# A change to a kernel

A Trainium2 kernel in Tile. Each change is traced through the code before it is run; then its result is given, and at the end why.

## The inputs

From the reference program:

~~~python
D_MODEL = 1024
BATCH = 1
SEQ = 512
DEPTH = 1
N_HEADS = 8
HEAD_DIM = 64
V_DIM = 2 * HEAD_DIM
QK_WIDTH = N_HEADS * 2 * HEAD_DIM
D_ATTN = N_HEADS * V_DIM
Q_BLOCK = 128
ROPE_THETA = 10000.0
D_RNN = D_MODEL
N_RNN_BLOCKS = 8
RNN_BLOCK = D_RNN // N_RNN_BLOCKS
CONV_WIDTH = 4
LRU_C = 8.0
D_FF = 4 * D_MODEL
N_BRANCH = 2
IN_COLS = 2 * D_RNN + 2 * QK_WIDTH + D_ATTN + N_BRANCH * D_MODEL
N_MOD = 6
NORM_EPS = 1e-6
kernel_name = "hybrid_rglru_diffattn_gated_block"
_first_inputs = setup_inputs
~~~

The reference program's inputs, by name, type and shape:

~~~text
x: float32 [1, 512, 1024]
c: float32 [1, 1024]
positions: int32 [1, 512]
w_ada: float32 [1, 1024, 6144]
b_ada: float32 [1, 6144]
w_in: float32 [1, 1024, 7168]
conv_w: float32 [1, 4, 1024]
conv_b: float32 [1, 1024]
rglru_wa: float32 [1, 8, 128, 128]
rglru_ba: float32 [1, 1024]
rglru_wx: float32 [1, 8, 128, 128]
rglru_bx: float32 [1, 1024]
rglru_lambda: float32 [1, 1024]
q_norm_gain: float32 [1, 64]
k_norm_gain: float32 [1, 64]
lambda_q1: float32 [1, 64]
lambda_k1: float32 [1, 64]
lambda_q2: float32 [1, 64]
lambda_k2: float32 [1, 64]
subln_gain: float32 [1, 128]
w_proj_rnn: float32 [1, 1024, 1024]
w_proj_attn: float32 [1, 1024, 1024]
w_out: float32 [1, 1024, 1024]
w_ff1: float32 [1, 1024, 4096]
w_ff2: float32 [1, 4096, 1024]
~~~

## The kernel

This version passes the check below.

~~~python
import math
import numpy as np
import concourse.bass as bass
import concourse.tile as tile
from concourse import mybir
from concourse.masks import make_identity, make_causal_mask
F32 = mybir.dt.float32
F32R = mybir.dt.float32r
BF16 = mybir.dt.bfloat16
I32 = mybir.dt.int32
AF = mybir.ActivationFunctionType
ALU = mybir.AluOpType
AX = mybir.AxisListType
P = 128
S = 512
D = 1024
KC = D // P
TB = S // P
NH = 8
EPS = 1e-6
LAM_INIT = 0.8 - 0.6 * math.exp(-0.3 * 0)
PLAN = ("g0/s0 s1/g1 g2/g3 s2/s3/q1 s4 g4 t1/s5 g5/s6 q2 s7 v1 g6/t2 p0/g7/p1 p2/p3/q3 p4/p5/p6/t3/"
        "p7/m0/m1 m2/m3/m4/m5/m6 m7")
UNITS = [4.25, 5.25, 6.0, 6.75, 5.75, 5.25, 1.75, 5.5]
STEPS = 14
OUT_AT = 2
QT0 = 1
ADA = (2, 4)
HP = 130
TABLES = 4
DV0, DV1 = (0,), (0,)
NWARM, NWARM2 = 2, 1
RSQRT_MAGIC = 0x5F3759DF
V_CW, V_CB, V_BA, V_BX, V_LAM, V_BADA, V_SUB = 0, 32, 40, 48, 56, 64, 112
N_VEC = 113
def build(tc, out, x, xT_in, c, pos, vecs, reps, ada, w_xr, w_xr7, w_qk, w_v, w_gr, w_gm, w_lru,
          w_pr, w_pa, w_out, w_ff1, w_ff2):
    nc = tc.nc
    from contextlib import ExitStack
    with ExitStack() as es:
        const = es.enter_context(tc.tile_pool(name="const", bufs=1))
        wpool = es.enter_context(tc.tile_pool(name="w", bufs=3))
        big = es.enter_context(tc.tile_pool(name="big", bufs=1))
        tmp = es.enter_context(tc.tile_pool(name="tmp", bufs=1))
        psum = es.enter_context(tc.tile_pool(name="ps", bufs=1, space=bass.MemoryType.PSUM))
        mix_es = ExitStack()
        mix = mix_es.enter_context(tc.tile_pool(name="mix", bufs=1))
        B_Q, B_Y, B_M, B_H, B_V, B_T, B_A, B_R = 12, 24, 8, 16, 8, 4, 6, 5
        def slot(tag, bufs, name, dt=F32):
            return (big if tag in "mh" else mix).tile([P, S], dt, name=name, tag=tag, bufs=bufs)
        def t_(name, dt=F32, tag="t"):
            return (tmp if tag == "t" else mix).tile([P, S], dt, name=name, tag=tag,
                                                     bufs=dict(t=B_T, a=B_A, r=B_R)[tag])
        def tiny(name, n, dt=F32):
            return tmp.tile([P, n], dt, name=name, tag=f"s{n}", bufs=4 if n >= 32 else 12)
        def bank(name, tag="mm", bufs=4, dt=F32):
            return psum.tile([P, S], dt, name=name, tag=tag, bufs=bufs)
        def rsqrt(dst, src, n, mul, eps, name):
            eng = nc.vector
            v = tiny(name + "v", n)
            eng.tensor_scalar(v, src, mul, eps, op0=ALU.mult, op1=ALU.add)
            y = tiny(name + "y0", n, I32)
            eng.tensor_scalar(y, v.bitcast(I32), -0.5, float(RSQRT_MAGIC), op0=ALU.mult, op1=ALU.add)
            y = y.bitcast(F32)
            for it in range(3):
                a = tiny(f"{name}a{it}", n)
                eng.tensor_tensor(a, y, y, op=ALU.mult)
                b = tiny(f"{name}b{it}", n)
                y2 = dst if it == 2 else tiny(f"{name}y{it + 1}", n)
                eng.scalar_tensor_tensor(b, a, -0.5, v, op0=ALU.mult, op1=ALU.mult)
                eng.scalar_tensor_tensor(y2, b, 1.5, y, op0=ALU.add, op1=ALU.mult)
                y = y2
        def after(later, earlier):
            tc.add_manual_dep(later.ins, earlier.ins.name,
                              mybir.DependencyInfo(mybir.DependencyClass.NoSync, mybir.DependencyReason.DATA),
                              reason="activation tables")
        def f32(t):
            return t.bitcast(F32)
        n_unit = [0]
        last_wh = [None]
        def load_w(src, n=1024):
            u = n_unit[0]
            n_unit[0] += 1
            w = wpool.tile([P, 1024], F32, name=f"w{u}", tag="w", bufs=3)
            nc.sync.dma_start(w[:, :n], src)
            wh = wpool.tile([P, 1024], F32R, name=f"wh{u}", tag="wh", bufs=2)
            wl = wpool.tile([P, 1024], F32R, name=f"wl{u}", tag="wl", bufs=2)
            with tc.high_priority(HP):
                i_w = nc.scalar.copy(wh[:, :n], w[:, :n])
                nc.vector.tensor_tensor(wl[:, :n], w[:, :n], f32(wh)[:, :n], op=ALU.subtract)
            last_wh[0] = i_w
            return wh, wl
        def mm3(ps, lh, ll, rh, rl, first, last, more=False):
            nc.tensor.matmul(ps, lh, rh, start=first, stop=False, skip_group_check=more)
            nc.tensor.matmul(ps, lh, rl, start=False, stop=False, skip_group_check=more)
            nc.tensor.matmul(ps, ll, rh, start=False, stop=last, skip_group_check=more)
        def project(src, act, name):
            wh, wl = load_w(src)
            ps = bank(name)
            for k in range(KC):
                c0 = slice(k * P, (k + 1) * P)
                mm3(ps, wh[:, c0], wl[:, c0], act[k][0], act[k][1], k == 0, k == KC - 1)
            return ps
        def split_l(dst, src, h):
            return nc.vector.tensor_tensor(dst, src, f32(h), op=ALU.subtract)
        c_sb = [t_(f"c_sb{i}") for i in range(2)]
        for i in range(2):
            nc.sync.dma_start(c_sb[i][0:1, :], c[:, i * S:(i + 1) * S])
        xt = [[slot("y", B_Y, f"x{i}_{j}") for j in range(2)] for i in range(TB)]
        for i in range(TB):
            for j in range(2):
                nc.sync.dma_start(xt[i][j], x[i][:, j * S:(j + 1) * S])
        vec = const.tile([P, N_VEC], F32, name="vec")
        nc.sync.dma_start(vec, vecs)
        ones = const.tile([P, P], F32, name="ones")
        nc.vector.memset(ones, 1.0)
        eps_t = const.tile([P, 1], F32, name="eps_t")
        nc.vector.memset(eps_t, EPS)
        ident = const.tile([P, P], F32, name="ident")
        make_identity(nc, ident)
        mask = const.tile([P, S], BF16, name="mask")
        nc.vector.memset(mask, 0.0)
        make_causal_mask(nc, mask[:, S - P:], 1e30)
        cb = const.tile([P, D], F32, name="cb")
        for i in range(2):
            pc = bank(f"pc{i}")
            nc.tensor.matmul(pc, ones[0:1, :], c_sb[i][0:1, :], start=True, stop=True)
            last_silu = nc.scalar.activation(cb[:, i * S:(i + 1) * S], pc, AF.Silu)
        warm = tiny("warm", 1)
        after(nc.scalar.activation(warm, eps_t, AF.Sqrt), last_silu)
        bada = const.tile([P, 48], F32, name="bada")
        nc.vector.tensor_copy(bada, vec[:, V_BADA:V_BADA + 48])
        for j in (1, 4):
            nc.vector.tensor_scalar(bada[:, j * 8:j * 8 + 8], vec[:, V_BADA + j * 8:V_BADA + j * 8 + 8],
                                    1.0, None, op0=ALU.add)
        mod = const.tile([P, 48], F32, name="mod")
        def ada_chunk(j, k):
            col = j * 8 + k
            w = wpool.tile([P, D], F32, name=f"ada{col}", tag="w", bufs=3)
            nc.sync.dma_start(w, ada[j, k])
            nc.vector.tensor_tensor_reduce(w, w, cb, 1.0, bada[:, col:col + 1], op0=ALU.mult,
                                           op1=ALU.add, accum_out=mod[:, col:col + 1])
        def ada_halves(j, k, prev=None):
            col = j * 8 + k
            start = bada[:, col:col + 1]
            for i in range(2):
                w = slot("q", B_Q, f"ada{col}_{i}")
                cols = slice(i * S, (i + 1) * S)
                nc.sync.dma_start(w, ada[j, k][:, cols])
                end = mod[:, col:col + 1] if i else tiny(f"adah{col}", 1)
                i_ = nc.vector.tensor_tensor_reduce(w, w, cb[:, cols], 1.0, start, op0=ALU.mult,
                                                    op1=ALU.add, accum_out=end)
                start = end
                if prev is not None:
                    after(i_, prev)
        def mcol(j, k):
            return mod[:, j * 8 + k:j * 8 + k + 1]
        ss = const.tile([P, TB], F32, name="ss")
        ssj = const.tile([P, TB, 2], F32, name="ssj")
        for i in range(TB):
            for j in range(2):
                if j == 0:
                    nc.scalar.activation(t_(f"sqx{i}_{j}"), xt[i][j], AF.Square, accum_out=ssj[:, i, j:j + 1])
                else:
                    nc.vector.tensor_tensor_reduce(t_(f"sqx{i}_{j}", tag="a"), xt[i][j], xt[i][j], 1.0, 0.0,
                                                   op0=ALU.mult, op1=ALU.add, accum_out=ssj[:, i, j:j + 1])
        ada_halves(1, 0)
        def warm_pe(i, prev=None):
            m = nc.tensor.matmul(bank(f"warm{i}", "o", 1), ones, xt[TB - 1][1], start=True, stop=True)
            if prev is not None:
                after(m, prev)
        for i in range(NWARM):
            warm_pe(i)
        nc.vector.tensor_tensor(ss, ssj[:, :, 0], ssj[:, :, 1], op=ALU.add)
        rs = const.tile([P, TB], F32, name="rs")
        rv, ry, ra = (tiny(f"rx{i}", TB) for i in range(3))
        nc.vector.tensor_scalar(rv, ss, 1.0 / D, EPS, op0=ALU.mult, op1=ALU.add)
        nc.scalar.activation(ry, ss, AF.Sqrt, bias=eps_t, scale=1.0 / D)
        nc.vector.reciprocal(ry, ry)
        nc.vector.tensor_tensor(ra, ry, ry, op=ALU.mult)
        nc.vector.scalar_tensor_tensor(ra, ra, -0.5, rv, op0=ALU.mult, op1=ALU.mult)
        nc.vector.scalar_tensor_tensor(rs, ra, 1.5, ry, op0=ALU.add, op1=ALU.mult)
        def bcast_cols(src, name, *where):
            dg = t_(name + "d")
            nc.vector.tensor_tensor(dg.rearrange("p (a b) -> p a b", b=P),
                                    ident[:, None, :].to_broadcast([P, TB, P]),
                                    src[:, :, None].to_broadcast([P, TB, P]), op=ALU.mult)
            pb = bank(name, *where)
            nc.tensor.matmul(pb, ones, dg, start=True, stop=True)
            return pb
        def scale_x(j, cols, dve, p_act=None):
            last = None
            for i in range(TB):
                t = xt[i][j][:, cols]
                if i in dve:
                    last = nc.vector.tensor_scalar(t, t, rs[:, i:i + 1], None, op0=ALU.mult)
                else:
                    i_ = nc.scalar.activation(t, t, AF.Copy, scale=rs[:, i:i + 1])
                    if p_act is not None:
                        after(i_, p_act)
            return last
        first_dve = scale_x(0, slice(0, P), (0, 2))
        ada_halves(0, 0, first_dve)
        NK = 7
        xr_ps = [bank(f"xr{n}", *(("mm", 4) if n < 4 else ("sc", 2) if n < 6 else ("o", 1))) for n in range(NK)]
        h = []
        tables_after, split0 = [], []
        def first_chunk(k):
            if k:
                ada_halves(1, k, split0[0])
                ada_halves(0, k)
            w = load_w(w_xr[k], NK * P)
            pt = bank(f"xT{k}", "tp", 1)
            for i in range(TB):
                tr = nc.tensor.transpose(pt[:, i * P:(i + 1) * P], xt[i][k // 4][:, (k % 4) * P:(k % 4 + 1) * P], ident)
            if k == 0:
                for i in range(NWARM2):
                    warm_pe(NWARM + i, tr)
            hh = slot("h", B_H, f"hh{k}", F32R)
            i_ = nc.scalar.activation(hh, pt, AF.Identity, bias=mcol(0, k), scale=mcol(1, k))
            if k:
                after(i_, last_wh[0])
            f = t_(f"hf{k}")
            i_h = nc.scalar.activation(f, pt, AF.Identity, bias=mcol(0, k), scale=mcol(1, k))
            hl = slot("h", B_H, f"hl{k}", F32R)
            i_l = split_l(hl, f, hh)
            tables_after.append(i_h)
            split0.append(i_l)
            h.append((hh, hl))
            if k < 2:
                if k == 0:
                    scale_x(0, slice(P, 2 * P), DV0, i_h)
                scale_x(k, slice(2 * P if k == 0 else 0, S), DV1, i_h)
            return w
        nxt = first_chunk(0)
        rep = mix.tile([P, 6, 64], F32, name="rep", tag="a", bufs=B_A)
        nc.sync.dma_start(rep, reps)
        pos_i = const.tile([P, TB], I32, name="pos_i")
        nc.sync.dma_start(pos_i, pos)
        for k in range(KC):
            wh, wl = nxt
            if k + 1 < KC:
                nxt = first_chunk(k + 1)
            for n in range(NK):
                c0 = slice(n * P, (n + 1) * P)
                mm3(xr_ps[n], wh[:, c0], wl[:, c0], *h[k], k == 0, k == KC - 1)
        def vtiny(name, n=8):
            return const.tile([P, n], F32, name=name)
        lamv = vec[:, V_LAM:V_LAM + 8]
        ab = vtiny("sp_ab")
        after(nc.scalar.activation(ab, lamv, AF.Abs), tables_after[TABLES])
        ex = vtiny("sp_ex")
        nc.scalar.activation(ex, ab, AF.Exp, scale=-1.0)
        den = vtiny("sp_den")
        nc.vector.tensor_scalar(den, ex, 2.0, None, op0=ALU.add)
        nc.vector.reciprocal(den, den)
        sv = vtiny("sp_s")
        nc.vector.tensor_tensor(sv, ex, den, op=ALU.mult)
        sq = vtiny("sp_sq")
        nc.vector.tensor_tensor(sq, sv, sv, op=ALU.mult)
        pl = vtiny("sp_p")
        nc.vector.tensor_scalar(pl, sq, 1.0 / 15, None, op0=ALU.mult)
        for d in (13, 11, 9, 7, 5, 3):
            nc.vector.scalar_tensor_tensor(pl, pl, 1.0 / d, sq, op0=ALU.add, op1=ALU.mult)
        nc.vector.scalar_tensor_tensor(pl, pl, 1.0, sv, op0=ALU.add, op1=ALU.mult)
        mx = vtiny("sp_mx")
        after(nc.vector.tensor_scalar(mx, lamv, -4.0, 0.0, op0=ALU.mult, op1=ALU.max), split0[TABLES])
        sp4 = vtiny("sp4")
        nc.vector.scalar_tensor_tensor(sp4, pl, 8.0, mx, op0=ALU.mult, op1=ALU.add)
        lam2 = const.tile([P, 2], F32, name="lam2")
        for i in range(2):
            lj = t_(f"lj{i}")[:, :64]
            i_ = nc.vector.tensor_tensor_reduce(lj, rep[:, 2 + 2 * i], rep[:, 3 + 2 * i], 1.0, 0.0,
                                                op0=ALU.mult, op1=ALU.add, accum_out=lam2[:, i:i + 1])
            after(i_, split0[TABLES])
        lame = const.tile([P, 2], F32, name="lame")
        nc.scalar.activation(lame, lam2, AF.Exp)
        nlam = const.tile([P, 1], F32, name="nlam")
        nc.vector.tensor_tensor(nlam, lame[:, 1:2], lame[:, 0:1], op=ALU.subtract)
        nc.vector.tensor_scalar(nlam, nlam, -LAM_INIT, None, op0=ALU.add)
        sg = const.tile([P, 1], F32, name="sg")
        i_ = nc.vector.tensor_scalar(sg, vec[:, V_SUB:V_SUB + 1], 1.0 - LAM_INIT, None, op0=ALU.mult)
        inv_freq = (np.float32(10000.0) ** (-np.arange(0, 64, 2, dtype=np.float32) / np.float32(64))).astype(np.float32)
        posf = const.tile([P, TB], F32, name="posf")
        after(nc.vector.tensor_copy(posf, pos_i), split0[TABLES])
        R = [P, TB, 32]
        def rtile(name):
            return mix.tile(R, F32, name=name, tag="a", bufs=B_A)
        fr = rtile("fr")
        for i in range(32):
            nc.gpsimd.memset(fr[:, :, i:i + 1], float(inv_freq[i]))
        ang = rtile("ang")
        nc.vector.tensor_tensor(ang, fr, posf[:, :, None].to_broadcast(R), op=ALU.mult)
        kk = rtile("kk")
        big_c = 12582912.0
        nc.vector.tensor_scalar(kk, ang, 1.0 / (2 * math.pi), big_c, op0=ALU.mult, op1=ALU.add)
        nc.vector.tensor_scalar(kk, kk, -big_c, None, op0=ALU.add)
        rest = 2 * math.pi
        r2 = lambda t: t.rearrange("p a b -> p (a b)")
        for i, bits in enumerate((5, 13, 21, 45)):
            part = round(rest * 2.0 ** bits) / 2.0 ** bits if i < 3 else rest
            rest -= part
            nc.vector.scalar_tensor_tensor(r2(ang), r2(kk), -part, r2(ang), op0=ALU.mult, op1=ALU.add)
        PI = 3.1415925
        nc.vector.tensor_scalar(ang, ang, PI, -PI, op0=ALU.min, op1=ALU.max)
        half_pi = const.tile([P, 1], F32, name="half_pi")
        nc.vector.memset(half_pi, math.pi / 2)
        sn = rtile("sn")
        nc.scalar.activation(sn, ang, AF.Sin)
        nc.scalar.activation(ang, ang, AF.Abs)
        cs = rtile("cs")
        nc.scalar.activation(cs, ang, AF.Sin, bias=half_pi, scale=-1.0)
        ct = const.tile([P, TB, 2, 64], F32, name="ct")
        st = const.tile([P, TB, 2, 64], F32, name="st")
        gq = rtile("gq").rearrange("p a b -> p (a b)").rearrange("p (a b) -> p a b", b=64)
        nc.vector.tensor_scalar(gq[:, 0], rep[:, 0], -0.125, None, op0=ALU.mult)
        nc.vector.tensor_copy(gq[:, 1], rep[:, 1])
        for m in range(2):
            for hf in range(2):
                g_own = gq[:, m, hf * 32:hf * 32 + 32][:, None, :].to_broadcast(R)
                g_oth = gq[:, m, 32 - hf * 32:64 - hf * 32][:, None, :].to_broadcast(R)
                nc.vector.tensor_tensor(ct[:, :, m, hf * 32:hf * 32 + 32], cs, g_own, op=ALU.mult)
                nc.vector.tensor_tensor(st[:, :, m, hf * 32:hf * 32 + 32], sn, g_oth, op=ALU.mult)
            nc.vector.tensor_scalar(st[:, :, m, 0:32], st[:, :, m, 0:32], -1.0, None, op0=ALU.mult)
        sp8 = vtiny("sp8")
        nc.vector.tensor_scalar(sp8, sp4, -2.0, None, op0=ALU.mult)
        def evac_xr(n, ps):
            t = slot("m", B_M, f"xrs{n}")
            nc.scalar.copy(t, ps)
            return t
        def lru_weights():
            wg = []
            for j in range(2):
                w = wpool.tile([P, 1024], F32, name=f"wg{j}", tag="w", bufs=3)
                nc.sync.dma_start(w, w_lru[j])
                halves = []
                for i in range(2):
                    wh = slot("v", B_V, f"wgh{j}_{i}", F32R)
                    wl = slot("v", B_V, f"wgl{j}_{i}", F32R)
                    nc.scalar.copy(wh, w[:, i * S:(i + 1) * S])
                    split_l(wl, w[:, i * S:(i + 1) * S], wh)
                    halves.append((wh, wl))
                wg.append(halves)
            return wg
        vcol = lambda base, n: vec[:, base + n:base + n + 1]
        def conv(n):
            cw = lambda j: vec[:, V_CW + n * 4 + j:V_CW + n * 4 + j + 1]
            xc = slot("y", B_Y, f"xc{n}")
            nc.scalar.activation(xc, xr[n], AF.Identity, bias=vcol(V_CB, n), scale=cw(3))
            for sft in (1, 2, 3):
                nc.vector.scalar_tensor_tensor(xc[:, sft:], xr[n][:, :S - sft], cw(3 - sft), xc[:, sft:],
                                               op0=ALU.mult, op1=ALU.add)
            return xc
        def gates(n, xc, prev):
            xh = t_(f"xch{n}", F32R)
            nc.scalar.copy(xh, xc)
            xl = t_(f"xcl{n}", F32R)
            split_l(xl, xc, xh)
            c0 = slice(n % 4 * P, (n % 4 + 1) * P)
            pg = [bank(f"pg{j}_{n}", "sc", 2) for j in range(2)]
            for j in range(2):
                mm3(pg[j], wg[j][n // 4][0][:, c0], wg[j][n // 4][1][:, c0], xh, xl, True, True)
            r = slot("y", B_Y, f"r{n}")
            after(nc.scalar.activation(r, pg[0], AF.Sigmoid, bias=vcol(V_BA, n)), prev)
            ig = t_(f"ig{n}", tag="a")
            after(nc.scalar.activation(ig, pg[1], AF.Sigmoid, bias=vcol(V_BX, n)), prev)
            nc.vector.tensor_tensor(xc, ig, xc, op=ALU.mult)
            th = slot("m", B_M, f"th{n}")
            last = nc.scalar.activation(th, r, AF.Tanh, scale=sp4[:, n:n + 1])
            return r, xc, th, last
        def lru_sqrt(n, u, th, prev):
            i = nc.scalar.activation(th, th, AF.Sqrt)
            after(i, prev)
            nc.vector.tensor_tensor(u, u, th, op=ALU.mult)
            return i
        def lru_scan(n, a, u, prev):
            after(nc.scalar.activation(a, a, AF.Exp, scale=sp8[:, n:n + 1]), prev)
            nc.vector.scalar_tensor_tensor(u, a, 1.0, u, op0=ALU.add, op1=ALU.mult)
            nc.vector.tensor_tensor_scan(u, a, u, 0.0, op0=ALU.mult, op1=ALU.add)
            return u
        def gelu_block(n):
            ps = project(w_gr[n], h, f"gr{n}")
            g = slot("y", B_Y, f"gel{n}")
            return g, nc.scalar.activation(g, ps, AF.Gelu_apprx_tanh)
        def y_rnn(n, hs, g):
            nc.vector.tensor_tensor(hs, hs, g, op=ALU.mult)
            yh = slot("y", B_Y, f"yh{n}", F32R)
            nc.scalar.copy(yh, hs)
            yl = slot("y", B_Y, f"yl{n}", F32R)
            split_l(yl, hs, yh)
            return yh, yl
        def run(gen):
            while True:
                try:
                    next(gen)
                except StopIteration as e:
                    return e.value
        def token_major(srcs, name):
            pss = [bank(f"{name}{t}") for t in range(TB)]
            for u in range(4):
                wh, wl = load_w(srcs[u])
                for t in range(TB):
                    tc0 = slice(t * P, (t + 1) * P)
                    for k2 in range(2):
                        k = 2 * u + k2
                        c0 = slice(k2 * S, (k2 + 1) * S)
                        mm3(pss[t], h[k][0][:, tc0], h[k][1][:, tc0], wh[:, c0], wl[:, c0],
                            k == 0, k == KC - 1)
                yield
            return pss
        def v_half(hf):
            pss = yield from token_major(w_v[hf], f"v{hf}_")
            vs = []
            for t in range(TB):
                v = slot("v", B_V, f"vs{hf}_{t}")
                nc.scalar.copy(v, pss[t])
                vs.append(v)
            return vs
        def qk_quarter(qt):
            pss = yield from token_major(w_qk[qt], f"qk{qt}_")
            s2 = tiny(f"qs{qt}", 32)
            rot = []
            v4 = lambda t: t.rearrange("p (m g d) -> p m g d", m=2, g=4)
            g8 = lambda t: t.rearrange("p (a b) -> p a b", b=64)
            for t in range(TB):
                raw = t_(f"raw{qt}_{t}", tag="r")
                nc.scalar.copy(raw, pss[t])
                rot.append(raw)
            for t in range(TB):
                raw = rot[t]
                sqt = t_(f"qsq{qt}_{t}", tag="r")
                nc.scalar.activation(sqt, raw, AF.Square)
                nc.vector.tensor_reduce(s2[:, t * 8:t * 8 + 8], g8(sqt), axis=AX.X, op=ALU.add)
                r4, s4 = v4(raw), v4(sqt)
                for hf in range(2):
                    a, b = slice(hf * 32, hf * 32 + 32), slice(32 - hf * 32, 64 - hf * 32)
                    nc.vector.tensor_tensor(s4[:, :, :, a], r4[:, :, :, b],
                                            st[:, t, :, None, a].to_broadcast([P, 2, 4, 32]), op=ALU.mult)
                nc.vector.tensor_tensor(r4, r4, ct[:, t, :, None, :].to_broadcast([P, 2, 4, 64]), op=ALU.mult)
                nc.vector.tensor_tensor(raw, raw, sqt, op=ALU.add)
            rq = tiny(f"rq{qt}", 32)
            rsqrt(rq, s2, 32, 1.0 / 64, EPS, f"rq{qt}")
            for t in range(TB):
                nc.vector.tensor_tensor(g8(rot[t]), g8(rot[t]),
                                        rq[:, t * 8:t * 8 + 8, None].to_broadcast([P, 8, 64]), op=ALU.mult)
            return rot
        def qk_transpose(qt, rot):
            res = []
            half = [slice(0, 64), slice(64, 128)]
            for j in (0, 2, 1, 3):
                pt = bank(f"qT{qt}_{j}", "tp", 1)
                for t in range(TB):
                    nc.tensor.transpose(pt[:, t * P:(t + 1) * P], rot[t][:, j * P:(j + 1) * P], ident)
                th = t_(f"qh{qt}_{j}", F32R)
                nc.scalar.copy(th, pt)
                tl = t_(f"ql{qt}_{j}", F32R)
                split_l(tl, pt, th)
                for m in range(2):
                    if j < 2:
                        st_ = slot("q", B_Q, f"qs{qt}_{j}_{m}", F32R)
                        nc.sync.dma_start(f32(st_)[half[0]], f32(th)[half[m]])
                        nc.sync.dma_start(f32(st_)[half[1]], f32(tl)[half[m]])
                        res.append(st_)
                    else:
                        pair = []
                        for x_, nm_ in ((th, "kh"), (tl, "kl")):
                            st_ = slot("q", B_Q, f"{nm_}{qt}_{j}_{m}", F32R)
                            nc.sync.dma_start(f32(st_)[half[0]], f32(x_)[half[m]])
                            nc.sync.dma_start(f32(st_)[half[1]], f32(x_)[half[m]])
                            pair.append(st_)
                        res.append(pair)
            return [((res[0], res[1]), (res[2], res[3])), ((res[4], res[5]), (res[6], res[7]))]
        def att(name, dt=F32):
            return t_(name, dt, "a")
        def softmax_step(hd, q, k, i, rr):
            n = (i + 1) * P
            nn = max(n, 256)
            qc = slice(i * P, (i + 1) * P)
            sums = tiny(f"sm{hd}_{i}", 2)
            es_ = []
            ps = [bank(f"sc{hd}_{i}_{m}", "sc", 2) for m in range(2)]
            for m in range(2):
                for r in range(2):
                    nc.tensor.matmul(ps[m][:, :nn], q[m][:, qc], k[m][r][:, :nn], start=r == 0, stop=r == 1)
            for m in range(2):
                nm = tiny(f"nm{hd}_{i}_{m}", 1)
                e = att(f"e{hd}_{i}_{m}")
                nc.vector.tensor_tensor_reduce(e[:, :n], ps[m][:, :n], mask[:, S - n:], 1.0, 1e30,
                                               op0=ALU.add, op1=ALU.min, accum_out=nm)
                nc.scalar.activation(e[:, :n], e[:, :n], AF.Exp, bias=nm, scale=-1.0,
                                     accum_out=sums[:, m:m + 1])
                es_.append(e)
            rc = rr[:, 2 * i:2 * i + 2]
            nc.vector.reciprocal(rc, sums)
            cc = tiny(f"cc{hd}_{i}", 1)
            nc.vector.scalar_tensor_tensor(cc, sums[:, 0:1], nlam, rc[:, 1:2], op0=ALU.mult, op1=ALU.mult)
            nc.vector.scalar_tensor_tensor(es_[0][:, :n], es_[1][:, :n], cc, es_[0][:, :n],
                                           op0=ALU.mult, op1=ALU.add)
            return es_[0]
        def weights_t(hd, a, i):
            n = (i + 1) * P
            pt = bank(f"aT{hd}_{i}", "tp", 1)
            for j in range(i + 1):
                nc.tensor.transpose(pt[:, j * P:(j + 1) * P], a[:, j * P:(j + 1) * P], ident)
            aT = att(f"aTs{hd}_{i}")
            if i % 2:
                nc.scalar.copy(aT[:, :n], pt[:, :n])
            else:
                nc.vector.tensor_copy(aT[:, :n], pt[:, :n])
            return aT
        def value_step(aT, i, v, vc, po):
            n = (i + 1) * P
            for j in range(i + 1):
                nc.tensor.matmul(po[:, i * P:n], aT[:, j * P:(j + 1) * P], v[j][:, vc * P:(vc + 1) * P],
                                 start=(j == 0), stop=(j == i))
        def head_norm(hd, po, rr):
            o1 = t_(f"o1{hd}")
            os_ = tiny(f"os{hd}", 4)
            nc.scalar.copy(o1, po)
            osq = t_(f"osq{hd}")
            for t in range(TB):
                nc.scalar.activation(osq[:, t * P:(t + 1) * P], o1[:, t * P:(t + 1) * P], AF.Square,
                                     accum_out=os_[:, t:t + 1])
            r0 = rr[:, 0:8:2]
            o2 = tiny(f"o2{hd}", 4)
            nc.vector.tensor_tensor(o2, r0, r0, op=ALU.mult)
            nc.vector.tensor_tensor(o2, o2, os_, op=ALU.mult)
            orr = tiny(f"or{hd}", 4)
            rsqrt(orr, o2, 4, 1.0 / P, EPS, f"or{hd}")
            nc.vector.tensor_tensor(orr, orr, r0, op=ALU.mult)
            o3 = lambda t: t.rearrange("p (a b) -> p a b", b=P)
            nc.vector.tensor_tensor(o3(o1), o3(o1), orr[:, :, None].to_broadcast([P, TB, P]), op=ALU.mult)
            return o1
        def head_out(hd, o1):
            pt = bank(f"yT{hd}", "tp", 1)
            for t in range(TB):
                nc.tensor.transpose(pt[:, t * P:(t + 1) * P], o1[:, t * P:(t + 1) * P], ident)
            yh = slot("y", B_Y, f"yah{hd}", F32R)
            nc.scalar.activation(yh, pt, AF.Copy, scale=sg)
            yl = slot("y", B_Y, f"yal{hd}", F32R)
            nc.vector.scalar_tensor_tensor(yl, pt, sg, f32(yh), op0=ALU.mult, op1=ALU.subtract)
            return yh, yl
        xr = [evac_xr(n, xr_ps[n]) for n in range(NK)]
        xr.append(evac_xr(NK, project(w_xr7, h, "xr7")))
        wg = lru_weights()
        qk0 = run(qk_quarter(0))
        gel, xcs = [], []
        for n in range(KC):
            gel.append(gelu_block(n))
            xcs.append(conv(n))
        lg = []
        gv = v_half(0)
        for n in range(KC):
            if n % 2 == 0:
                next(gv)
            lg.append(gates(n, xcs[n], gel[-1][1]))
            if n == QT0:
                qk0 = qk_transpose(0, qk0)
        v0 = run(gv)
        sqs = [lru_sqrt(n, lg[n][1], lg[n][2], lg[-1][3]) for n in range(KC)]
        y_att = [None] * NH
        th0, m0, th1 = [], [], []
        qks, vs = {0: qk0}, {0: v0}
        yr = []
        def gate(n, th):
            ps = project(w_gm[n], h, f"gm{n}")
            nc.scalar.activation(th, ps, AF.Tanh, scale=0.5)
            return th
        def gate0(n):
            th0.append(gate(n, slot("m", B_M, f"m0_{n}")))
        def proj_rnn(n):
            pp = project(w_pr[n], yr, f"pr{n}")
            nc.vector.scalar_tensor_tensor(th0[n], th0[n], 1.0, pp, op0=ALU.add, op1=ALU.mult)
            m0.append(th0[n])
        def fill():
            rot = {}
            for group in PLAN.split("/"):
                for op in group.split():
                    o, n = op[0], int(op[1:])
                    if o == "g":
                        gate0(n)
                    elif o == "s":
                        hs = lru_scan(n, lg[n][0], lg[n][1], sqs[-1])
                        yr.append(y_rnn(n, hs, gel[n][0]))
                    elif o == "q":
                        rot[n] = yield from qk_quarter(n)
                    elif o == "t":
                        qks[n] = qk_transpose(n, rot.pop(n))
                    elif o == "v":
                        vs[n] = yield from v_half(n)
                    elif o == "p":
                        proj_rnn(n)
                        ada_chunk(ADA[0], n)
                    elif o == "m":
                        th1.append(gate(KC + n, slot("y", B_Y, f"thg{KC + n}")))
                        ada_chunk(ADA[1], n)
                if o not in "qv":
                    yield
        def heads():
            todo, out_ = [], None
            for hd in range(NH):
                while hd // 2 not in qks or hd // 4 not in vs:
                    yield "need"
                q, k = qks[hd // 2][hd % 2]
                rr = tiny(f"rr{hd}", 8)
                po = None
                for i in range(TB):
                    a = softmax_step(hd, q, k, i, rr)
                    yield hd
                    if i == 0:
                        po = bank(f"po{hd}", "o", 1)
                    if i == OUT_AT and out_ is not None:
                        y_att[hd - 1] = head_out(hd - 1, out_)
                    for d in todo:
                        d()
                        yield hd
                    aT = []
                    todo = [lambda hd=hd, a=a, i=i, aT=aT: aT.append(weights_t(hd, a, i)),
                            lambda i=i, aT=aT, hd=hd, po=po: value_step(aT[0], i, vs[hd // 4], hd % 4, po)]
                for d in todo:
                    d()
                    yield hd
                todo = []
                out_ = head_norm(hd, po, rr)
                yield hd
            y_att[NH - 1] = head_out(NH - 1, out_)
        fl = fill()
        cost = 0.0
        for hd in heads():
            if hd == "need":
                next(fl, None)
                continue
            cost += UNITS[hd] / STEPS
            while cost > 0:
                next(fl, None)
                cost -= 1.0
        for _ in fl:
            pass
        mg = []
        for n in range(KC):
            pp = project(w_pa[n], y_att, f"pa{n}")
            ada_chunk(3, n)
            th = t_(f"mg{n}")
            nc.vector.scalar_tensor_tensor(th, th1[n], 1.0, pp, op0=ALU.add, op1=ALU.mult)
            nc.vector.tensor_tensor(th, th, m0[n], op=ALU.add)
            mh = slot("y", B_Y, f"mh{n}", F32R)
            nc.scalar.copy(mh, th)
            ml = slot("q", B_Q, f"ml{n}", F32R)
            split_l(ml, th, mh)
            mg.append((mh, ml))
        g1h = const.tile([P, 8], F32, name="g1h")
        nc.vector.tensor_scalar(g1h, mod[:, 16:24], 0.5, None, op0=ALU.mult)
        x1, hu = [], []
        acc = t_("acc", tag="a")
        for n in range(KC):
            po = project(w_out[n], mg, f"wo{n}")
            xo = t_(f"xo{n}", tag="r")
            nc.sync.dma_start(xo, xT_in[n])
            t = slot("m", B_M, f"x1_{n}")
            nc.vector.scalar_tensor_tensor(t, po, g1h[:, n:n + 1], xo, op0=ALU.mult, op1=ALU.add)
            x1.append(t)
            if n == 0:
                nc.scalar.activation(acc, t, AF.Square)
            else:
                s = t_(f"sq1_{n}")
                nc.scalar.activation(s, t, AF.Square)
                nc.vector.tensor_tensor(acc, acc, s, op=ALU.add)
            uh = slot("y", B_Y, f"huh{n}", F32R)
            nc.scalar.activation(uh, t, AF.Copy, scale=mcol(4, n))
            ul = slot("y", B_Y, f"hul{n}", F32R)
            nc.vector.scalar_tensor_tensor(ul, t, mcol(4, n), f32(uh), op0=ALU.mult, op1=ALU.subtract)
            hu.append((uh, ul))
        shf = const.tile([P, 8, 2], F32R, name="shf")
        nc.vector.tensor_copy(shf[:, :, 0:1], mod[:, 24:32, None])
        nc.vector.tensor_tensor(shf[:, :, 1:2], mod[:, 24:32, None], f32(shf)[:, :, 0:1], op=ALU.subtract)
        pss = bank("ss2", "tp", 1)
        for t in range(TB):
            nc.tensor.matmul(pss[:, 2 * t:2 * t + 2], acc[:, t * P:(t + 1) * P], ones[:, 0:2], start=True, stop=True)
        rs2 = tiny("rs2", 4)
        rsqrt(rs2, pss[:, 0:2 * TB:2], 4, 1.0 / D, EPS, "r2")
        rb2p = bcast_cols(rs2, "rb2", "sc", 2)
        rb2 = t_("rb2s")
        nc.scalar.copy(rb2, rb2p)
        NU = 2
        early = []
        pcs = bank("shift2w", "o", 1)
        for n in range(NU):
            wh, wl = load_w(w_ff1[0, n])
            ps = bank(f"f1e{n}")
            for k in range(KC):
                c0 = slice(k * P, (k + 1) * P)
                mm3(ps, wh[:, c0], wl[:, c0], hu[k][0], hu[k][1], k == 0, k == KC - 1)
            for k in range(KC):
                c0 = slice(k * P, (k + 1) * P)
                nc.tensor.matmul(pcs[:, 2 * n:2 * n + 2], wh[:, c0], shf[:, k], start=k == 0, stop=False)
                nc.tensor.matmul(pcs[:, 2 * n:2 * n + 2], wl[:, c0], shf[:, k], start=False, stop=k == KC - 1)
            early.append(ps)
        shw = const.tile([P, NU], F32, name="shw")
        nc.vector.tensor_reduce(shw, pcs[:, :2 * NU].rearrange("p (a b) -> p a b", b=2), axis=AX.X, op=ALU.add)
        h2 = []
        for k in range(KC):
            t = t_(f"h2f{k}")
            nc.vector.scalar_tensor_tensor(t, x1[k], mcol(4, k), rb2p, op0=ALU.mult, op1=ALU.mult)
            hh = slot("h", B_H, f"h2h{k}", F32R)
            nc.scalar.activation(hh, t, AF.Identity, bias=mcol(3, k))
            hl = slot("h", B_H, f"h2l{k}", F32R)
            nc.vector.scalar_tensor_tensor(hl, t, mcol(3, k), f32(hh), op0=ALU.add, op1=ALU.subtract)
            h2.append((hh, hl))
        mix_es.close()
        ff = es.enter_context(tc.tile_pool(name="ff", bufs=1))
        C = [[[ff.tile([P, S], F32, name=f"C{r}{c}{t}", tag="c", bufs=8) for t in range(2)]
              for c in range(2)] for r in range(2)]
        H2 = S // 2
        def hidden_relu(qd, n, dst):
            if qd == 0 and n < NU:
                nc.vector.tensor_tensor(dst, early[n], rb2, op=ALU.mult)
                nc.scalar.activation(dst, dst, AF.Relu, bias=shw[:, n:n + 1])
            else:
                ps = project(w_ff1[qd, n], h2, f"f1_{qd}_{n}")
                nc.scalar.activation(dst, ps, AF.Relu)
        def hidden(qd, ahead):
            raw = [ff.tile([P, 4, S], F32, name=f"r2_{qd}_{c}", tag="raw", bufs=2) for c in range(2)]
            for n in range(KC):
                rl = raw[n // 4][:, n % 4, :]
                if n < len(ahead):
                    nc.scalar.activation(rl, ahead[n], AF.Square)
                else:
                    hidden_relu(qd, n, rl)
                    nc.scalar.activation(rl, rl, AF.Square)
                if qd in (1, 2) and n >= 4:
                    ada_chunk(5, 4 * (qd - 1) + n - 4)
            return raw
        def out_product(qd, raw, beside):
            A = [[raw[k][:, :, r * H2:(r + 1) * H2] for k in range(2)] for r in range(2)]
            B = {}
            def src_b(k, c, hf):
                k0 = (4 * k + 2 * hf) * P
                return w_ff2[qd, 4 * c:4 * c + 4, :, k0:k0 + 2 * P].rearrange("n p f -> p n f")
            def load_b(name, *parts):
                res = []
                for hf in range(2):
                    b = ff.tile([P, 4, 2 * P], F32, name=f"b{qd}_{name}{hf}", tag="b", bufs=8)
                    nc.sync.dma_start(b, src_b(*parts[0], hf))
                    for p_ in parts[1:]:
                        nc.gpsimd.dma_start(b, src_b(*p_, hf), accum_op=ALU.add)
                    res.append(b)
                return res
            def get_b(k, c):
                if (k, c) not in B:
                    B[k, c] = load_b(f"{k}{c}", (k, c))
                return B[k, c]
            by_dma = qd == 3
            def b_sum(name, acc, k, c, *parts):
                if not by_dma:
                    sums(acc, get_b(k, c))
                    return acc
                if acc is None:
                    return load_b(name, *parts, (k, c))
                for hf, b in enumerate(acc):
                    nc.gpsimd.dma_start(b, src_b(k, c, hf), accum_op=ALU.add)
                return acc
            def split_a(src, name, parts=1):
                ah = ff.tile([P, 4, H2], F32R, name=f"{name}h{qd}", tag="ah", bufs=3)
                al = ff.tile([P, 4, H2], F32R, name=f"{name}l{qd}", tag="al", bufs=3)
                for i in range(parts):
                    q = slice(i * 4 // parts, (i + 1) * 4 // parts)
                    nc.scalar.copy(ah[:, q], src[:, q])
                    split_l(al[:, q], src[:, q], ah[:, q])
                return ah, al
            def split_b(b, name, odd):
                v = b.rearrange("p n (k f) -> p k n f", f=P)
                if odd:
                    wh = wpool.tile([P, 1024], F32R, name=f"{name}h", tag="wh", bufs=2)
                    wl = wpool.tile([P, 1024], F32R, name=f"{name}l", tag="wl", bufs=2)
                else:
                    wh = ff.tile([P, 1024], F32R, name=f"{name}h", tag="bh", bufs=2)
                    wl = ff.tile([P, 1024], F32R, name=f"{name}l", tag="bl", bufs=2)
                v4 = lambda t: t.rearrange("p (k n f) -> p k n f", k=2, f=P)
                with tc.high_priority(HP):
                    nc.scalar.copy(v4(wh), v)
                    nc.vector.tensor_tensor(v4(wl), v, f32(v4(wh)), op=ALU.subtract)
                flat = lambda t: t.rearrange("p (k f) -> p k f", k=2)
                return flat(wh), flat(wl)
            seen = set()
            def add_c(r, c, ps, sign):
                for t in range(2):
                    dst = C[r][c][t]
                    if qd == 0 and (r, c, t) not in seen:
                        seen.add((r, c, t))
                        nc.scalar.activation(dst, ps[t], AF.Copy, scale=float(sign))
                    else:
                        nc.vector.tensor_tensor(dst, dst, ps[t], op=ALU.add if sign > 0 else ALU.subtract)
            def product(name, a, bs, ps, first):
                fs = [split_b(b, f"{name}_{qd}_{i}", i) for i, b in enumerate(bs)]
                for hf in range(2):
                    for t in range(2):
                        for kk in range(2):
                            k = 2 * hf + kk
                            ts = slice(t * P, (t + 1) * P)
                            mm3(ps[t], a[0][:, k, ts], a[1][:, k, ts], fs[hf][0][:, kk], fs[hf][1][:, kk],
                                first and k == 0, k == 3, not first)
            def last_product(a, bs):
                fs = [split_b(b, f"pl_{i}", i) for i, b in enumerate(bs)]
                for n in range(4):
                    ps = bank(f"pl{n}")[:, :H2]
                    fc = slice(n * P, (n + 1) * P)
                    for k in range(4):
                        wh, wl = (w[:, k % 2, fc] for w in fs[k // 2])
                        mm3(ps, wh, wl, a[0][:, k], a[1][:, k], k == 0, k == 3)
                    cols = slice(H2, S)
                    nc.vector.scalar_tensor_tensor(x1[n][:, cols], ps, mcol(5, n), x1[n][:, cols],
                                                   op0=ALU.mult, op1=ALU.add)
                    nc.sync.dma_start(out[n][:, cols], x1[n][:, cols])
            def sums(dsts, srcs):
                with tc.high_priority(HP):
                    for d, s_ in zip(dsts, srcs):
                        nc.vector.tensor_tensor(d, d, s_, op=ALU.add)
            X = [bank(f"X{qd}_{t}", "sc", 2) for t in range(2)]
            b11 = get_b(0, 0)
            product("p1", split_a(A[0][0], "a11", 2), b11, X, True)
            sx = ff.tile([P, 4, H2], F32, name=f"sx{qd}", tag="sx", bufs=1)
            with tc.high_priority(HP):
                for i in range(2):
                    q = slice(2 * i, 2 * i + 2)
                    nc.vector.tensor_tensor(sx[:, q], A[1][0][:, q], A[1][1][:, q], op=ALU.subtract)
                s1 = split_a(sx, "s1", 2)
            add_c(0, 0, X, 1)
            def second():
                a12 = split_a(A[0][1], "a12", 2)
                Y = [bank(f"Y{qd}_{t}") for t in range(2)]
                product("p2", a12, get_b(1, 0), Y, True)
                add_c(0, 0, Y, 1)
            if qd == 3:
                second()
            t1 = b_sum("t1", None if by_dma else b11, 0, 1, (0, 0))
            Z = [bank(f"Z{qd}_{t}") for t in range(2)]
            product("p5", s1, t1, Z, True)
            beside()
            with tc.high_priority(HP):
                nc.vector.tensor_tensor(sx, sx, A[0][0], op=ALU.subtract)
                s2 = split_a(sx, "s2")
            add_c(1, 1, Z, 1)
            t2 = b_sum("t2", None if by_dma else t1, 1, 1, (0, 0), (0, 1))
            product("p6", s2, t2, X, False)
            beside()
            with tc.high_priority(HP):
                nc.vector.tensor_tensor(sx, sx, A[0][1], op=ALU.add)
                s4 = split_a(sx, "s4")
            add_c(0, 1, X, -1)
            product("p3", s4, get_b(1, 1), Z, False)
            nc.vector.tensor_tensor(A[0][0], A[0][0], A[1][0], op=ALU.subtract)
            s3 = split_a(A[0][0], "s3")
            add_c(0, 1, Z, 1)
            t3 = b_sum("t3", None if by_dma else get_b(0, 1), 1, 1, (0, 1))
            product("p7", s3, t3, X, False)
            add_c(1, 1, X, -1)
            if qd < 3:
                second()
            a22 = split_a(A[1][1], "a22")
            t4 = b_sum("t4", t2, 1, 0)
            if qd < 3:
                product("p4", a22, t4, X, False)
                add_c(1, 0, X, 1)
                return
            add_c(1, 0, X, 1)
            for n in range(4):
                finish(n, 0, 2)
            for n in range(4):
                finish(n, 2, 4, False)
            for n in range(4, KC):
                finish(n, 0, 4)
            last_product(a22, t4)
        n_fin = [0]
        def finish(n, t0, t1, store=True):
            pt = bank(f"cT{n}_{t0}", *(("tp", 1), ("o", 1))[n_fin[0] % 2])
            n_fin[0] += 1
            for t in range(t0, t1):
                nc.tensor.transpose(pt[:, t * P:(t + 1) * P], C[t // 2][n // 4][t % 2][:, n % 4 * P:(n % 4 + 1) * P],
                                    ident)
            cols = slice(t0 * P, t1 * P)
            nc.vector.scalar_tensor_tensor(x1[n][:, cols], pt[:, cols], mcol(5, n), x1[n][:, cols],
                                           op0=ALU.mult, op1=ALU.add)
            if store:
                nc.sync.dma_start(out[n][:, cols], x1[n][:, cols])
        ahead = []
        for qd in range(4):
            raw = hidden(qd, ahead)
            ahead = []
            def beside():
                if qd < 3:
                    ahead.append(t_(f"ahead{qd + 1}_{len(ahead)}"))
                    hidden_relu(qd + 1, len(ahead) - 1, ahead[-1])
            beside()
            out_product(qd, raw, beside)
def layout(inputs):
    f = {k: np.asarray(v) for k, v in inputs.items()}
    con = np.ascontiguousarray
    def blocks(w):
        kk, nn = w.shape
        return con(w.reshape(kk // P, P, nn // P, P).transpose(2, 1, 0, 3)).reshape(nn // P, P, kk)
    def rows2(w):
        return con(w.reshape(4, 2, P, S).transpose(0, 2, 1, 3)).reshape(4, P, 2 * S)
    w_in = f["w_in"][0]
    xr, gr, q, k, v = (w_in[:, i * D:(i + 1) * D] for i in range(5))
    gm = w_in[:, 5 * D:7 * D]
    feat = lambda a: a.reshape(-1, P).T
    vecs = np.concatenate([
        f["conv_w"][0].reshape(4, KC, P).transpose(2, 1, 0).reshape(P, 32),
        feat(f["conv_b"][0]), feat(f["rglru_ba"][0]), feat(f["rglru_bx"][0]), feat(f["rglru_lambda"][0]),
        feat(f["b_ada"][0]), f["subln_gain"][0][:, None]], axis=1)
    reps = np.stack([f[n][0] for n in ("q_norm_gain", "k_norm_gain", "lambda_q1", "lambda_k1",
                                       "lambda_q2", "lambda_k2")])
    lru = lambda w: w[0].transpose(1, 0, 2).reshape(P, D)
    ff2 = f["w_ff2"][0]
    return {
        "x": con(f["x"].reshape(TB, P, D)),
        "xT_in": con(f["x"][0].T).reshape(KC, P, S),
        "c": con(f["c"]),
        "pos": con(f["positions"].reshape(TB, P).T),
        "vecs": con(vecs),
        "reps": con(np.broadcast_to(reps, (P, 6, 64))),
        "ada": con(f["w_ada"][0].T).reshape(6, KC, P, D),
        "w_xr": con(xr[:, :7 * P]).reshape(KC, P, 7 * P),
        "w_xr7": blocks(xr[:, 7 * P:])[0],
        "w_qk": np.stack([rows2(np.concatenate([q[:, t * 256:t * 256 + 256], k[:, t * 256:t * 256 + 256]], axis=1))
                          for t in range(4)]),
        "w_v": np.stack([rows2(v[:, t * S:(t + 1) * S]) for t in range(2)]),
        "w_gr": blocks(gr),
        "w_gm": blocks(gm),
        "w_lru": np.stack([lru(f["rglru_wa"]), lru(f["rglru_wx"])]),
        "w_pr": blocks(f["w_proj_rnn"][0]),
        "w_pa": blocks(f["w_proj_attn"][0]),
        "w_out": blocks(f["w_out"][0]),
        "w_ff1": blocks(f["w_ff1"][0]).reshape(4, KC, P, D),
        "w_ff2": np.stack([blocks(ff2[t * D:(t + 1) * D]) for t in range(4)]),
    }
def kernel(**inputs):
    import concourse.bacc as bacc
    from concourse.bass_utils import run_bass_kernel_spmd
    nc = bacc.Bacc("TRN2", target_bir_lowering=False, num_devices=1)
    arrays, args = {}, {}
    for name, a in layout(inputs).items():
        arrays[f"in_{name}"] = a
        args[name] = nc.dram_tensor(f"in_{name}", a.shape, mybir.dt.from_np(a.dtype), kind="ExternalInput").ap()
    out = nc.dram_tensor("out_dram", (KC, P, S), F32, kind="ExternalOutput").ap()
    with tile.TileContext(nc) as tc:
        build(tc, out, **args)
    r = run_bass_kernel_spmd(nc, [arrays], core_ids=[0])
    y = np.asarray(r.results[0]["out_dram"])
    return np.ascontiguousarray(y.reshape(D, S).T).reshape(1, S, D)
~~~

## The check

Each version is built for the chip and then run in the instruction-level simulator with its race detector on. The run must end, and the outputs must be finite and agree with the reference within bounds. A version can fail by a data race, a semaphore race, a deadlock, NaN or inf, wrong values, a read of memory that it has not written, or a refusal by the build. The simulator fills memory that was never written with NaN and refuses most reads of bytes that still belong to an earlier tile. Tile gives a tile its slot at its first write; tiles of one tag take their slots in the order in which the code first writes them, while other ready work may be reordered; a deadlock over slots is found when the kernel is built. The race detector takes semaphore waits and drains, with what follows from them, as order. Queue order serves between TensorE's matmuls and transposes, except in the row-tile case below; on another engine it does not order a compute instruction's write after an earlier compute instruction's read, whatever the distance. It also counts as data races, when nothing orders them, two engines on one PSUM bank and 32-partition quadrant, reads included; two matmuls from different row tiles of one tiling mode into one bank and quadrant; and two Pool instructions in which different Q7 cores both read or both write the same 16 partitions, the cores being counted from each operand's start partition. A wait on an engine's compute instruction covers its earlier compute instructions. Most reads of SBUF or PSUM bytes last written under another tensor's name are refused, padding included.

## Change 1, to the kernel above

~~~diff
--- before.py
+++ after.py
@@ -451,9 +451,10 @@
                 pt = bank(f"qT{qt}_{j}", "tp", 1)
                 for t in range(TB):
                     nc.tensor.transpose(pt[:, t * P:(t + 1) * P], rot[t][:, j * P:(j + 1) * P], ident)
-                th = t_(f"qh{qt}_{j}", F32R)
+                tag = "t" if qt else "a"
+                th = t_(f"qh{qt}_{j}", F32R, tag)
                 nc.scalar.copy(th, pt)
-                tl = t_(f"ql{qt}_{j}", F32R)
+                tl = t_(f"ql{qt}_{j}", F32R, tag)
                 split_l(tl, pt, th)
                 for m in range(2):
                     if j < 2:
@@ -543,17 +544,27 @@
         xr = [evac_xr(n, xr_ps[n]) for n in range(NK)]
         xr.append(evac_xr(NK, project(w_xr7, h, "xr7")))
         wg = lru_weights()
-        qk0 = run(qk_quarter(0))
+        qk0 = qk_quarter(0)
+        for n in range(4):
+            next(qk0)
+            for i in range(2):
+                ada_halves(ADA[0], 2 * n + i)
+        qk0 = run(qk0)
         gel, xcs = [], []
         for n in range(KC):
             gel.append(gelu_block(n))
             xcs.append(conv(n))
+            if n >= 4:
+                ada_halves(ADA[1], n - 4)
         lg = []
         gv = v_half(0)
         for n in range(KC):
             if n % 2 == 0:
                 next(gv)
             lg.append(gates(n, xcs[n], gel[-1][1]))
+            if n == 0:
+                for i in range(4, KC):
+                    ada_halves(ADA[1], i)
             if n == QT0:
                 qk0 = qk_transpose(0, qk0)
         v0 = run(gv)
@@ -590,10 +601,8 @@
                         vs[n] = yield from v_half(n)
                     elif o == "p":
                         proj_rnn(n)
-                        ada_chunk(ADA[0], n)
                     elif o == "m":
                         th1.append(gate(KC + n, slot("y", B_Y, f"thg{KC + n}")))
-                        ada_chunk(ADA[1], n)
                 if o not in "qv":
                     yield
         def heads():
~~~

### Trace

1. The diff, in order.
 - `qk_transpose`: `th` and `tl` for qt 0 move from tag "t" (pool tmp, 4 slots) to tag "a" (pool mix, 6 slots). qt 1 to 3 stay in "t".
 - `qk_quarter(0)` is stepped by hand four times, with `ada_halves(ADA[0], 2*n+i)` after each step, and is then run out.
 - The gelu loop: `ada_halves(ADA[1], n-4)` for n of 4 to 7.
 - The gates loop, n = 0: `ada_halves(ADA[1], i)` for i of 4 to 7.
 - `fill`: both `ada_chunk` calls go, under "p" and under "m". Tags touched: a, t, q, s1, w; tensors: `mod`, `bada`, `cb`.

2. The new tag. `t_(f"qh{qt}_{j}", F32R, tag)` matches `t_(name, dt, tag)`. With "a" it picks `mix` and `bufs=B_A`. A tile is 512 × 4 = 2048 bytes in either dtype, the size of the other [P, S] tiles of "a", so the tag grows by nothing. `tag` is local to the function and `bank` is given its own "tp". `nc.scalar.copy(th, pt)` writes all of `th`, and `split_l` all of `tl`, before the DMAs read their halves. No byte is read under an old name.

3. Can tag "a" lock up? First writes in code order: the rotary tiles, ig0, ig1, then qh0_0, ql0_0, qh0_2, ql0_2, qh0_1, ql0_1, qh0_3, ql0_3, then ig2. ig0 is freed by `tensor_tensor(xc, ig, xc)`, which waits on nothing later. qh0_0 and ql0_0 are freed once four DMA writes of halves (two m, two tensors) have read them. The j = 2 pair is freed after eight DMAs, since each tensor is copied to both halves for each m. Those DMAs need q slots, taken up in step 4. ig2 comes later but nothing in `qk_transpose(0, ...)` reads ig2 or a gate of n = 2, so no cycle starts there. After that, `e0_0_0` and the rest wait on ig7, which the gates free.

4. Tag "q" has 12 slots. `qk_transpose` takes 4 tiles for j of 0 and 1 and 2 × 2 × 2 = 8 for j of 2 and 3, which is 12, the whole tag, and they stay until heads 0 and 1 are done. Does any `ada_halves` come after that and before the heads? The order is: 16 tiles in the qk loop (j = 2), 8 in the gelu loop (j = 4, k 0 to 3), 8 at gates n = 0, and only then `qk_transpose` at n = `QT0` = 1. All 32 new tiles are ahead of it. Each is filled by one DMA and freed by its own reduce, which needs `cb`, `bada` and, for the second half, the first half's sum. None depends on the transposes. The tag drains.

5. The s1 tag. Each call makes `tiny(f"adah{col}", 1)`, 12 slots, freed when the second reduce reads it as `start`. The sixteen new ones stand in code order before `nm0_0_0`; each depends only on its own chain. The second reduce reads a [P, 1] value that the previous Vector instruction may just have written. The Trainium skill's Vector page warns that a same-engine read of such a value without a semaphore is stale; here Tile tracks the read-after-write on the tile and emits the wait. In-place `w, w` has the same access pattern for input and output.

6. Is the generator stepped the right number of times? `qk_quarter` starts with `yield from token_major`, which yields once after each u of 0 to 3. Four `next(qk0)` calls use up those four yields. `run(qk0)` then resumes after the last yield, gets `pss`, runs the norm and rotary part, which has no yield, and catches `StopIteration` with `rot`. No `StopIteration` escapes from the loop. The later `qk_transpose(0, qk0)` receives the list. The four "mm" banks open from the first step to the evacuation; `ada_halves` takes no PSUM, and no other project comes in between, so the banks do not run short.

7. Which columns of `mod` are now written? j = 2: 2n + i for n 0 to 3 and i 0 to 1 gives 0 to 7, columns 16 to 23. j = 4: n - 4 gives 0 to 3, then `range(4, KC)` gives 4 to 7, columns 32 to 39. Readers: `g1h` reads 16:24 and `mcol(4, n)` reads 32 to 39, both after the heads. j = 3 and j = 5 keep their `ada_chunk`. No column is left unwritten or written twice. Tile names ada16_0 to ada39_1 are new and distinct.

8. Values. A half starts from `bada[:, col:col+1]`; the second starts from the first's sum and writes `mod`. The two DMA sources are `[:, 0:512]` and `[:, 512:1024]`, paired with the same columns of `cb`. The sum is the full dot product with the bias once; for j = 4 `bada` carries the extra 1.0, as `ada_chunk` would have used. Only rounding order differs.

9. The removed calls. `ada_chunk` took a "w" slot and one Vector reduce; later "w" tiles had only slot order from it. `proj_rnn(n)` and `gate` read no `mod`, so no wait they relied on goes. `th1` and `m0` appends stay.

10. New neighbours. The added DMAs sit on the SP queue between weight loads and may hold it until a q slot frees; that slot is freed by a Vector reduce whose DMA was issued earlier, so the queue does not wait on itself. The added reduces are Vector only, with both inputs at partition 0 and none in PSUM. Activation tables are untouched. `mix` is still open, since `mix_es.close()` comes after `h2`.

11. Weighing. The riskiest new access is the set of q and a slots around `qk_transpose(0, ...)`; it is closed because every ada half is written before the twelve long-lived tiles and frees itself, and ig2 feeds none of the transposes. No fault was met in coverage, generator steps, names or space. The forecast is a pass, with slot scheduling the remaining doubt.

Verdict before the run: it passes the check (chance of passing: 93 in 100).

### Result

The version passed the check. It also gave the right result on a Trainium2 chip.

## Why change 1 passed

A near version deadlocked:

~~~text
DeadlockException: Deadlock detected!
Tile ada36_0_1523 (needed by I-1524, InstDMACopy from kernel.py::149) is waiting for a slot of tag 'q' of pool 'mix' (bufs=12); all of that tag's slots are held by kh0_2_0_1445, kh0_2_1_1451, kh0_3_0_1481, kh0_3_1_1487, kl0_2_0_1448, kl0_2_1_1454, kl0_3_0_1484, kl0_3_1_1490, qs0_0_0_1430, qs0_0_1_1433, qs0_1_0_1466, qs0_1_1_1469.
Tile sc0_1_0_1804 (needed by I-1806, InstMatmult from kernel.py::485) is waiting for a slot of tag 'sc' of pool 'ps' (bufs=2); all of that tag's slots are held by sc0_0_0_1751, sc0_0_1_1752.
[cut]
~~~

From that version to this one:

~~~diff
--- before.py
+++ after.py
@@ -555,4 +555,6 @@
             gel.append(gelu_block(n))
             xcs.append(conv(n))
+            if n >= 4:
+                ada_halves(ADA[1], n - 4)
         lg = []
         gv = v_half(0)
@@ -560,8 +562,8 @@
             if n % 2 == 0:
                 next(gv)
-            if n < 4:
-                for i in range(2):
-                    ada_halves(ADA[1], 2 * n + i)
             lg.append(gates(n, xcs[n], gel[-1][1]))
+            if n == 0:
+                for i in range(4, KC):
+                    ada_halves(ADA[1], i)
             if n == QT0:
                 qk0 = qk_transpose(0, qk0)
~~~

The place where it could most easily have broken is tag "q": 12 slots, and `qk_transpose(0, qk0)` writes exactly 12 long-lived tiles, 4 `qs` and 8 `kh`/`kl`. They are read by the score matmuls in `softmax_step`, so they are freed only once heads 0 and 1 have run. Any "q" tile that the code writes between that call and the heads must wait for them.

The near version called `ada_halves(ADA[1], 2 * n + i)` for n < 4. At n = 2 that is k = 4, column 4 · 8 + 4 = 36, after the transposes at `QT0` = 1. The message names ada36_0 waiting for "q" with those 12 tiles as holders.

The heads could not free them: likely because `adah36` precedes `nm0_0_0` in tag "s1", whose first writes keep code order, so the first reduce over `sc0_0_0` cannot run and sc0_1_0 waits too. The cut message does not print that link.

In this version columns 32 to 35 are written in the gelu loop and `if n == 0:` writes 36 to 39, all before `if n == QT0:`. Each tile is freed by its own reduce. The deciding rule, slots given in code order of first writes, comes from the check's text; the message confirms the wait.

The trace in hindsight. The forecast was right. Step 4 decided it: it counted 12 lasting tiles against 12 slots and placed all 32 new tiles ahead of them (16, 8 and 8, recounted), which is exactly what the near version violates with ada36_0. Step 5 set the `adah` tiles before `nm0_0_0` in "s1", the likely second half of that deadlock. The pass settles the slot-scheduling doubt of step 11 for the build; the separate chip run gave the right result.

To carry over. When loads are moved into a tag whose slots a later call fills completely with tiles held until much later work, check that every new tile of that tag is written in code before that call, and that its release needs nothing after it.
